# A change to a kernel

A Trainium2 kernel in raw Bass. Each change is traced through the code before it is run; then its result is given, and at the end why.

## The inputs

From the reference program:

~~~python
D_MODEL = 2048
BATCH = 1
SEQ = 256
DEPTH = 1
CHUNK = 64
Q_BLOCK = 128
SB_HEADS = 8
SB_HEAD_DIM = 128
SB_WIDTH = SB_HEADS * SB_HEAD_DIM
SGU_GROUPS = 8
SGU_GROUP_DIM = 128
SGU_WIDTH = SGU_GROUPS * SGU_GROUP_DIM
SGU_LEN = 128
D_FF = 4 * D_MODEL
IN_COLS = 3 * SB_WIDTH + 2 * SGU_WIDTH + 2 * D_MODEL
EPS = 1e-6
GRID_W = 64
CTX_LEN = 256
D_MIX = D_MODEL
HEAD_DIM = 128
NA_WIDTH = D_MIX // 2
NA_HEADS = NA_WIDTH // HEAD_DIM
NA_KH = 8
NA_KW = 16
FN_WIDTH = D_MIX // 4
FN_GROUPS = 4
FN_GROUP_DIM = FN_WIDTH // FN_GROUPS
HY_WIDTH = D_MIX - NA_WIDTH - FN_WIDTH
HY_ORDER = 2
HY_BANDS = 16
HY_EMB = 1 + 2 * HY_BANDS
HY_FILTER_HIDDEN = 64
HY_FAST_DECAY = 0.3
HY_SLOW_DECAY = 1.5
HY_TARGET = 1e-2
HY_MIN_DECAY = math.log(HY_TARGET) / HY_SLOW_DECAY
HY_MAX_DECAY = math.log(HY_TARGET) / HY_FAST_DECAY
CONV_W = 3
D_FF_2 = 11 * D_MODEL // 4
D_IN = 3 * NA_WIDTH + FN_WIDTH + (HY_ORDER + 1) * HY_WIDTH
N_MOD = 6
_drawn_inputs = setup_inputs
def setup_inputs(seed=0):
    out = dict(first_inputs(seed))
    for name, value in second_inputs(seed + 1).items():
        if name != "x":
            out[name + "_2"] = value
    return out
def setup_inputs(seed=0):
    import zlib
    import numpy as np
    out = dict(_drawn_inputs(seed))
    spreads = {}
    factors = {'g_q': 7.911,
     'g_k': 7.71,
     'sgu_ln_g': 3.755,
     'sgu_ln_b': 8.0,
     'b_spatial': 3.613,
     'ada_b_2': 3.287,
     'norm1_g_2': 8.0,
     'norm2_g_2': 8.0,
     'na_rpb_2': 64.0,
     'hy_conv_b_2': 33.996,
     'hy_b1_2': 8.0,
     'hy_b2_2': 8.0,
     'hy_freq_2': 8.0,
     'hy_bias_2': 8.0,
     'mix_norm_g_2': 29.558,
     'ffn_conv_b_2': 23.864,
     'final_norm_g_2': 7.538}
    for name, (base, spread) in spreads.items():
        noise = np.random.default_rng([zlib.crc32(name.encode()), seed]).standard_normal(out[name].shape)
        drawn = base * np.exp(spread * noise) if base else spread * noise
        out[name] = jnp.asarray(drawn.astype(out[name].dtype))
    for name, factor in factors.items():
        out[name] = (out[name] * factor).astype(out[name].dtype)
    return out
~~~

## The kernel

This version passes the check below. Parts that the changes do not touch are left out, as marked.

~~~python
import math
import numpy as np
import concourse.bass as bass
from concourse import mybir
from contextlib import ExitStack
P = 128
T = 256
TT = T // P
D = 2048
KC = D // P
NB = 512
FT = NB // P
SLOTS = 4
HEADS = 8
DH = 128
CHUNK = 64
GRID_W, NA_KH, NA_KW = 64, 8, 16
ROWS = T // GRID_W
FNG = 4
HW = 512
HT = HW // P
D_FF1, D_FF2 = 8192, 5632
STEPS1, STEPS2 = D_FF1 // NB, D_FF2 // NB
N_MOD = 6
# ... lines 25 to 28 left out
COLS = {}
# ... lines 30 to 33 left out
    COLS[_name] = (_n, _w)
    _n += _w
NCOLS = _n
# ... lines 37 to 44 left out
C_IN2 = C_FF1_TAIL + 3 * SLOTS
C_OUT2 = C_IN2 + 10 * SLOTS
# ... lines 47 to 51 left out
Q_IN2 = Q_FF1_TAIL + 9
# ... lines 53 to 61 left out
ADA_GROUPS = N_MOD * KC // FT
# ... lines 63 to 67 left out
T_BIAS, T_ATT2 = 17, 21
# ... lines 69 to 72 left out
class Place:
    def __init__(self, base, i=None, per=0):
        self.base, self.i, self.per = base, i, per
    def plus(self, n):
        return Place(self.base + n, self.i, self.per)
    def value(self, mul=1, plus=0):
        v = self.base * mul + plus
        return v if self.i is None else self.i * (self.per * mul) + v
    def turns(self, n, plus=0, mul=1):
        v = (self.base // n + plus) * mul
        return v if self.i is None else self.i * (self.per // n * mul) + v
    def since(self, n):
        return self.i is not None or self.base >= n
    @property
    def slot(self):
        return self.base % 2
class Chain:
    def __init__(self, eng, sem):
        self.eng, self.sem, self.n = eng, sem, 0
    def did(self, ins):
        ins.then_inc(self.sem, 1)
        self.n += 1
# ... lines 95 to 108 left out
def build_program(nc, d, out):
# ... lines 110 to 114 left out
    with ExitStack() as ctx:
        def at(name, shape, offset, dt=f32):
            return nc.alloc_sbuf_tensor_at(name, shape, dt, offset=base + offset)
        def sem(name):
            return ctx.enter_context(nc.semaphore(name))
        K = 1024
# ... lines 121 to 130 left out
        CON = 128 * K + 288
        cols = at("cols", [P, NCOLS], CON)
# ... lines 133 to 143 left out
        AR = small + 5664
# ... lines 145 to 170 left out
        t1 = 112 * K + 192
# ... lines 172 to 190 left out
        q2 = at("q2", [P, HEADS, T], AR)
        k2 = at("k2", [P, HEADS, T], AR + 8 * K)
        v2 = at("v2", [P, TT, 1024], AR + 16 * K)
        kc2 = at("kc2", [P, HEADS, T], AR + 24 * K)
        vc2 = at("vc2", [P, TT, 1024], AR + 32 * K)
        CH = at("CH", [P, KC, T], AR + 40 * K, f32r)
        CL = at("CL", [P, KC, T], AR + 56 * K, f32r)
        bia = at("bia", [P, TT, HEADS * ROWS, GRID_W], AR + 40 * K)
        hyC = at("hyC", [P, 12, T], AR + 56 * K)
        fX = at("fX", [P, TT, 512], AR + 68 * K)
        fY = at("fY", [P, FNG, T], AR + 68 * K)
        S2 = at("S2", [P, 2, 2 * T], t1)
# ... lines 203 to 211 stand in the diff
        YS = at("YS", [P, 4, HW], AR + 48 * K)
# ... lines 213 to 225 stand in the diff
        fT = [at("fT0", [P, TT, HT, P], AR + 40 * K), at("fT1", [P, TT, HT, P], t1 + 4 * K)]
        PS = ctx.enter_context(nc.psum_tensor("PS", [P, 8, 512], f32))
        def acc_ws(s):
            return PS[:, 2 * s:2 * s + 2, :].rearrange("p b (h t) -> p (b h) t", t=T)
        def acc_as(s):
            return PS[:, 2 * s:2 * s + 2, :]
        def bank(n):
            return PS[:, n, :]
        def ctx_as(n):
            return PS[:, 4 + 2 * (n % 2):6 + 2 * (n % 2), :]
# ... lines 236 to 247 left out
        acc_free = [sem("acc_free0"), sem("acc_free1")]
# ... lines 249 to 257 left out
        ada_acc = sem("ada_acc")
        ada_sum = sem("ada_sum")
        act_own = sem("act_own")
        dve_own = sem("dve_own")
        names = (
            "cols_in mats_in eps_set ln_in cx_in bias_in four_in e_in mlp_in mlp3_in gi_in outs norm_sq norm_sum "
            "norm_rt last_x idle_set in_sq norm_h ctx_sq qk_sqd qk_sum qk_rt q_done z_done zs_done zneg_done l_done lk_done cum_done "
# ... lines 265 to 271 stand in the diff
        block = ctx.enter_context(nc.Block())
        @block.sync
        def _(sp):
            def load(c, src):
                if c.since(SLOTS):
                    sp.wait_ge(hi_done, c.value(2, -6))
                    sp.wait_ge(lo_done, c.value(2, -6))
                sp.dma_start(RAW[:, c.base % SLOTS], src).then_inc(raw_in[c.base % SLOTS], 16)
# ... lines 280 to 288 left out
            def load_x(n):
                sp.dma_start(X[:, 4 * n:4 * n + 4, :], xq[n]).then_inc(x_in[n], 16)
            sp.dma_start(cols[:, :], d["cols"]).then_inc(sm["cols_in"], 16)
            load_x(0)
            def load_piece1(c):
                a, n = divmod(c - T_ADA, S_ADA)
                if 0 <= a < ADA_GATE and n in ADA_AT[a]:
                    n = ADA_AT[a].index(n)
                    order = 8 * a + n
                    if order >= 2:
                        sp.wait_ge(ada1_acc, 4 * order - 4)
                    if a == 5:
                        sp.wait_ge(sm["s_done"], 4)
# ... lines 302 to 304 left out
            for c in range(C_FF1):
# ... lines 306 to 314 left out
                if c == 0:
                    sp.dma_start(RAW[:, 0, 0:HF], src[:, 0:HF, :]).then_inc(w_first, 16)
                    sp.dma_start(RAW[:, 0, HF:FT], src[:, HF:FT, :]).then_inc(raw_in[0], 16)
# ... lines 318 to 322 left out
                if c == 2:
                    load_x(3)
                    sp.dma_start(mats[:, :, :], d["mats"]).then_inc(sm["mats_in"], 16)
                if c == 7:
                    for dst, name in ((lng[:, :], "ln_g"), (lnb[:, :], "ln_b"),
                                      (bsp[:, :, :], "b_sp"), (wsp[:, :, :], "w_sp")):
                        sp.dma_start(dst, d[name]).then_inc(sm["ln_in"], 16)
                load_piece1(c - 2)
            def load_piece(a, n, order):
                if order.since(2):
                    sp.wait_ge(ada_acc, order.value(2, -2))
# ... lines 334 to 348 left out
            sp.wait_ge(pe_half, 2 * C_FF1)
            sp.dma_start(CX[:, :, :], d["ctx"].rearrange("(k p) t -> p k t", p=P)).then_inc(sm["cx_in"], 16)
            ff1_step(Place(0), True)
            ff1_step(Place(1))
            with sp.Fori(0, FF1_ITERS) as i:
                ff1_step(Place(2, i, 2))
                ff1_step(Place(3, i, 2))
            for s in range(3 * SLOTS):
                g, r = divmod(s, SLOTS)
                load(Place(C_FF1_TAIL + s), cut(w_ff1, r, (STEPS1 - 1) * NB) if g == 0 else
                     w_ff2[STEPS1 - 3 + g][:, :, r * NB:(r + 1) * NB])
                if s < 2:
                    load_piece(Place(ADA_GROUPS - 3), s + 6, Place(8 * (STEPS1 - 2) + s - 2))
                for n in range(16):
                    if ADA_TAIL[n] == s - 1:
# ... lines 364 to 388 stand in the diff
                out2_load(t)
            def ff2_step(j):
                c, _ = ff2_place(j)
                wide(c, w_up, j.value(NB, NB))
                wide(c.plus(SLOTS), w_up, j.value(NB, D_FF2 + NB))
                down(c.plus(2 * SLOTS), w_down, j)
            wide(Place(C_FF2), w_up, 0)
# ... lines 396 to 401 left out
            for n in range(4):
                sp.wait_ge(sm["norm_h"], QUARTERS[N_LAST] + n + 1)
                sp.dma_start(out.rearrange("(k p) t -> p k t", p=P)[:, 4 * n:4 * n + 4, :],
                             NT[:, 4 * n:4 * n + 4, :]).then_inc(sm["outs"], 16)
            sp.wait_ge(sm["outs"], 64)
        @block.scalar
        def _(act):
            own = Chain(act, act_own)
            A = nc.scalar.activation
            def logs_and_exps():
                act.preload_act_table_set("natural_log_exp_and_others")
            def high_half(c, h):
                if c.i is None and c.base == 0:
                    act.wait_ge(raw_in[0] if h else w_first, 16)
                elif h == 0:
                    act.wait_ge(raw_in[c.base % SLOTS], c.turns(SLOTS, 1, 16))
# ... lines 418 to 420 left out
                A(WH[:, c.base % 2, hs], RAW[:, c.base % SLOTS, hs], ACT.Copy).then_inc(hi_done, 1)
            def high(c):
                high_half(c, 0)
                high_half(c, 1)
            def done(c):
                act.wait_ge(pe_half, c.value(2, 2))
            def evac(c, q, dst, fn, ws=True, scale=1.0):
                done(c)
                A(dst, acc_ws(q.slot) if ws else acc_as(q.slot), fn, scale=scale).then_inc(acc_free[q.slot], 1)
# ... lines 430 to 451 left out
            def last_squares(dst, q, before):
                for k in range(4):
                    if k < 3:
                        act.wait_ge(sm["last_x"], before + k + 1)
                    else:
                        act.wait_ge(acc_free[q.slot], q.turns(2, 1))
                    A(dst[:, 12 + k, :], X[:, 12 + k, :], ACT.Square).then_inc(sm["norm_sq"], 1)
# ... lines 459 to 503 left out
            for n in (2, 3):
                A(NT[:, 4 * n:4 * n + 4, :], X[:, 4 * n:4 * n + 4, :], ACT.Square).then_inc(sm["in_sq"], 1)
# ... lines 506 to 543 left out
            def attention_step(h, t):
                if t == 1:
# ... lines 546 to 548 left out
                    A(zs[:, :], bank(4)[:, 0:384], ACT.Copy, scale=SCALE).then_inc(sm["zs_done"], 1)
# ... lines 550 to 552 left out
                    A(zneg[:, :], zneg[:, :], ACT.Ln, bias=1.0).then_inc(sm["l_done"], 1)
# ... lines 554 to 558 left out
                if t == 5:
                    act.wait_ge(sm["pv_done"], h + 1)
                    A(qT[:, h, :], bank(5)[:, 0:T], ACT.Copy).then_inc(sm["o_done"], 1)
            def branch_high(n):
                done(Place(C_OAB - 4 + n))
                if n == 0:
                    act.wait_ge(sm["o_done"], HEADS)
                    act.wait_ge(sm["s_done"], 4)
                split_high(XH, (qT if n < 2 else uT)[:, 4 * (n % 2):4 * (n % 2) + 4, :], n)
            def residual_high(n):
                q = Place(Q_OUT1 + n)
                act.wait_ge(acc_free[q.slot], q.turns(2, 1))
                gain_high("g_ff", n)
            for c in range(6, C_OAB):
# ... lines 573 to 582 left out
                if T_QK <= c < T_QK + 16 and (c - T_QK) % 4 == 0:
                    n = (c - T_QK) // 4
                    q = Place(n)
                    act.wait_ge(acc_free[q.slot], q.turns(2, 1))
# ... lines 587 to 629 left out
            def hidden_high(q, j):
                act.wait_ge(acc_free[q.slot], q.turns(2, 1))
                if j.since(1):
                    act.wait_ge(sm["hid_lo"], j.value())
                A(HH[:, j.base % 2], FR[:, :, :], ACT.Square).then_inc(sm["hid_hi"], 1)
                A(FQ[:, :, :], FR[:, :, :], ACT.Square).then_inc(sm["relu_sq"], 1)
            def context_norm(step, s):
                if step == 0 and 1 <= s < 5:
# ... lines 638 to 640 left out
                    A(CSQ[:, 4 * n:4 * n + 4, :], CX[:, 4 * n:4 * n + 4, :], ACT.Square).then_inc(sm["ctx_sq"], 1)
# ... lines 642 to 668 left out
            def project2_out(n):
                c, q = Place(C_IN2 + 4 * n + 3), Place(Q_IN2 + n)
                t4 = slice(4 * (n % 2), 4 * (n % 2) + 4)
                c5 = slice((n % 2) * NB, (n % 2 + 1) * NB)
                if n < 2:
                    evac(c, q, k2[:, t4, :], ACT.Copy)
                    A(kc2[:, t4, :], ctx_ws(n), ACT.Copy).then_inc(sm["ctx_free"], 1)
                elif n < 4:
                    evac(c, q, v2[:, :, c5], ACT.Copy, ws=False)
                    A(vc2[:, :, c5], ctx_as(n), ACT.Copy).then_inc(sm["ctx_free"], 1)
                elif n < 6:
                    evac(c, q, q2[:, t4, :], ACT.Copy, scale=SCALE)
                elif n == 6:
                    evac(c, q, fX[:, :, :], ACT.Copy, ws=False)
            def attention2_step(t):
                u = t - T_ATT2 - 2
                if 0 <= u < 2 * HEADS:
                    b = u % 2
                    act.wait_ge(sm["sm_done"], u + 1)
                    if u >= 2:
                        act.wait_ge(sm["tp_done"], u - 1)
                    A(P2[:, b, :], S2[:, b, :], ACT.Exp, bias=smx[:, b, 0:1],
                      accum_out=smx[:, b, 1:2]).then_inc(sm["exp_done"], 1)
                u = t - T_ATT2 - 6
                if 0 <= u < 2 * HEADS and u % 2:
# ... lines 694 to 710 stand in the diff
                    A(hdn1[:, :], sr[0:64, 0, :], ACT.Sin).then_inc(sm["mlp_sin"], 1)
# ... lines 712 to 717 stand in the diff
                    .then_inc(sm["fq_done"], 1)
            def fourier_ends():
                act.wait_ge(sm["fq_done"], 2)
                A(fY[:, :, 0:T:P], fQ[:, :, 0:T:P], ACT.Copy).then_inc(sm["fy_ends"], 1)
            def spectrum(n):
                act.wait_ge(sm["ks_ps"], n + 1)
                A(KS[:, n // 4, n % 4, :], bank(n % 2), ACT.Copy).then_inc(sm["ks_done"], 1)
            def to_tokens(o):
                for t in range(TT):
                    act.wait_ge(sm["zt_ps"], TT * o + t + 1)
                    A(zt[:, t, :], bank(2 + t), ACT.Copy).then_inc(sm["zt_done"], 1)
            def group_high(norm, n):
                act.wait_ge(sm["norm_h"], QUARTERS[norm] + n - {N_A: 0, N_F: 2, N_H: 3}[norm] + 1)
                split_high(XH, SM[:, 4 * n:4 * n + 4, :], n)
# ... lines 732 to 750 stand in the diff
            for n in range(4):
                spectrum(n)
            group_high(N_A, 0)
            group_high(N_A, 1)
            for n in range(4, 8):
                spectrum(n)
            root(N_F, 512)
            to_tokens(1)
            group_high(N_F, 2)
            high(Place(C_OUT2 + 2))
            high(Place(C_OUT2 + 3))
# ... lines 762 to 768 left out
            def hidden_gate(c, q, j):
# ... lines 770 to 772 left out
                A(GS[:, :, :], acc_ws(q.slot), ACT.Copy).then_inc(acc_free[q.slot], 1)
# ... lines 774 to 776 left out
            def hidden_high2(q, j):
                act.wait_ge(acc_free[q.slot], q.turns(2, 1))
                A(HH[:, j.base % 2], FQ[:, :, :], ACT.Copy).then_inc(sm["hid_hi"], 1)
# ... lines 780 to 807 left out
        def _(dve):
            own = Chain(dve, dve_own)
            V = nc.vector
            stt, tt, ts = V.scalar_tensor_tensor, V.tensor_tensor, V.tensor_scalar
# ... lines 812 to 819 left out
            def low(c):
                low_half(c, 0)
                low_half(c, 1)
            def done(c):
                dve.wait_ge(pe_half, c.value(2, 2))
            def settled(ins):
                own.did(ins)
                own.settle()
            def quarter(x, n):
                return x[:, 4 * n:4 * n + 4, :]
            def folded(dst, n):
                k = 4 * n
                settled(tt(dst[:, k:k + 2, :], dst[:, k:k + 2, :], dst[:, k + 2:k + 4, :], ALU.add))
                tt(dst[:, k, :], dst[:, k, :], dst[:, k + 1, :], ALU.add).then_inc(sm["norm_sq"], 1)
# ... lines 834 to 837 left out
            def add_squares(dst, n, part):
                settled(tt(quarter(dst, 0), quarter(dst, 0), quarter(dst, n), ALU.add))
                if part:
                    folded(dst, 0)
# ... lines 842 to 940 left out
            def scaled_out(g):
                done(Place(4 * g + 3))
                tt(quarter(qT, g), acc_ws(g), rt_in[:, :].unsqueeze(1).to_broadcast([P, FT, T]), ALU.mult)\
                    .then_inc(acc_free[g], 1)
# ... lines 945 to 1004 left out
            def mod_out(a):
                dve.wait_ge(sm["mt_done"], a.value(1, 1))
                n = a.value(FT)
                for v in range(2 if a.i is None and a.base < ADA_GATE else 1):
                    dst = mod[:, n:n + FT, v] if a.i is None else mod[:, bass.ds(n, FT), v]
                    ins = V.reduce_sum(dst, bank(column_bank(a) + v).rearrange("p (f c) -> p f c", c=P), AX.X)
                ins.then_inc(sm["mod_done"], 1)
# ... lines 1012 to 1086 left out
            def residual(g):
                q = Place(Q_OUT1 + g)
                done(Place(C_OUT1 + 4 * g + 3))
                tt(quarter(X, g), acc_ws(q.slot), quarter(X, g), ALU.add).then_inc(acc_free[q.slot], 1)
            def residual_squares(c0, q0, g, residual):
                residual(g)
                q = Place(q0 + g)
                dve.wait_ge(acc_free[q.slot], q.turns(2, 1))
# ... lines 1095 to 1116 left out
            def relu_scaled(c, q, j):
# ... lines 1118 to 1121 left out
                stt(FR[:, :, :], acc_ws(q.slot), 0.0, rt_ff1.unsqueeze(1).to_broadcast([P, FT, T]), ALU.max, ALU.mult)\
                    .then_inc(acc_free[q.slot], 1)
# ... lines 1124 to 1129 left out
            def down_out(q, c, s):
                done(c)
                tt(quarter(X, s), acc_ws(q.slot), quarter(X, s), ALU.add).then_inc(acc_free[q.slot], 1)
# ... lines 1133 to 1135 left out
            def add_ada_bias(n0, n1):
                dve.wait_ge(sm["mod_done"], n1 // FT)
                for a in range(2 if n0 == 0 else 1):
                    own.did(tt(mod[:, n0:n1, a], mod[:, n0:n1, a], col("ada_b", n0, n1 - n0), ALU.add))
                own.settle()
# ... lines 1141 to 1154 left out
            def add_piece(a, n, order):
                dve.wait_ge(ada_in[order.base % 2], order.turns(2, 1, 16))
# ... lines 1157 to 1165 left out
                if n == 7:
                    dve.wait_ge(ada_acc, order.value(2, 2))
                    acc = adac[:, a.base % 2, :, :]
                    tt(acc[:, 0, :], acc[:, 0, :], acc[:, 1, :], ALU.add).then_inc(ada_sum, 1)
# ... lines 1170 to 1193 left out
            def complete(q, n, part):
                dve.wait_ge(acc_free[q.slot], q.turns(2, 1))
# ... lines 1196 to 1229 left out
            def attention2_step(t):
                u = t - T_ATT2 - 1
                if 0 <= u < 2 * HEADS:
                    b, h, tile = u % 2, u // 2, u % 2
                    dve.wait_ge(sm["sc_done"], u + 1)
                    if u >= 2:
                        dve.wait_ge(sm["exp_done"], u - 1)
                    if u == 0:
                        dve.wait_ge(sm["bias_in"], 16)
                    own.did(tt(S2[:, b, 0:T].rearrange("p (r c) -> p r c", c=GRID_W),
                               bank(4 + b)[:, 0:T].rearrange("p (r c) -> p r c", c=GRID_W),
                               bia[:, tile, ROWS * h:ROWS * h + ROWS, :], ALU.add))
                    own.did(V.tensor_copy(S2[:, b, T:2 * T], bank(4 + b)[:, T:2 * T]))
                    own.settle()
                    settled(V.reduce_max(smx[:, b, 3:4], S2[:, b, :], AX.X))
                    ts(smx[:, b, 0:1], smx[:, b, 3:4], -1.0, None, ALU.mult).then_inc(sm["sm_done"], 1)
                u = t - T_ATT2 - 2
                if 0 <= u < 2 * HEADS:
                    b = u % 2
                    dve.wait_ge(sm["exp_done"], u + 1)
                    settled(V.reciprocal(smx[:, b, 2:3], smx[:, b, 1:2]))
                    ts(P2[:, b, :], P2[:, b, :], smx[:, b, 2:3], None, ALU.mult).then_inc(sm["pn_done"], 1)
                u = t - T_ATT2 - 4
                if 0 <= u < 2 * HEADS:
                    h, tile = u // 2, u % 2
                    dve.wait_ge(sm["tp_done"], u + 1)
                    if h >= 2:
                        dve.wait_ge(sm["pv2_done"], h - 1)
                    V.tensor_copy(PT[:, h % 2, :, tile * P:(tile + 1) * P],
                                  bank(6).rearrange("p (k q) -> p k q", q=P)).then_inc(sm["pt_done"], 1)
            def short_conv(m, tap):
                q = Place(Q_IN2 + 7 + m)
                src = acc_ws(q.slot)
                done(Place(C_IN2 + 4 * (7 + m) + 3))
                for k in range(4):
                    n = 4 * m + k
                    w = col("hy_w", 12 * (1, 0, 2)[tap] + n)
                    if tap == 0:
                        ins = ts(hyC[:, n, :], src[:, k, :], w, col("hy_b", n), ALU.mult, ALU.add)
                    elif tap == 1:
                        ins = stt(hyC[:, n, 1:T], src[:, k, 0:T - 1], w, hyC[:, n, 1:T], ALU.mult, ALU.add)
                    else:
                        ins = stt(hyC[:, n, 0:T - 1], src[:, k, 1:T], w, hyC[:, n, 0:T - 1], ALU.mult, ALU.add)
                if tap < 2:
# ... lines 1274 to 1287 stand in the diff
            def sine_argument(n):
# ... lines 1289 to 1328 stand in the diff
                    dve.wait_ge(sm["hf_done"], n)
                b = 4 + 2 * (n % 2)
                ins = tt(hSD[:, o, :, t, :], PS[:, b:b + 2, :], dec[:, t, :].unsqueeze(1).to_broadcast([P, 2, HW]),
                         ALU.mult)
                if t == 0:
# ... lines 1334 to 1339 stand in the diff
                dve.wait_ge(sm["ks_done"], 4 * o + 4)
                dve.wait_ge(sm["hf_done"], 4)
                if o:
                    dve.wait_ge(sm["ys_done"], o)
                    dve.wait_ge(sm["fold_done"], o + 1)
                re, im = PS[:, 4:6, :], PS[:, 6:8, :]
                own.did(tt(pp[:, 0], re, KS[:, o, 0:2, :], ALU.mult))
                own.did(tt(pp[:, 1], im, KS[:, o, 2:4, :], ALU.mult))
                own.settle()
                settled(tt(YS[:, 0:2, :], pp[:, 0], pp[:, 1], ALU.subtract))
# ... lines 1350 to 1352 left out
                tt(YS[:, 2:4, :], pp[:, 0], pp[:, 1], ALU.add).then_inc(sm["ys_done"], 1)
            def gated_output(o):
                dve.wait_ge(sm["ys_done"], o + 1)
# ... lines 1356 to 1368 left out
                dve.wait_ge(sm["yi_ps"], o + 1)
# ... lines 1370 to 1373 left out
                if o == 0:
# ... lines 1375 to 1378 left out
                    tt(fT[1][:, 1], zT2[:, 0], zT2[:, 1], ALU.subtract).then_inc(sm["fold_done"], 1)
                else:
                    own.did(tt(gate[:, :, 0:P], tmp[:, 0], gate[:, :, 0:P], ALU.mult))
                    tt(gate[:, :, P:T], tmp[:, 1, :, P - 1::-1], gate[:, :, P:T], ALU.mult).then_inc(sm["hz_done"], 1)
# ... lines 1383 to 1387 left out
            dve.wait_ge(sm["fy_done"], 1)
# ... lines 1389 to 1397 left out
            dve.wait_ge(sm["zf_ps"], 2)
# ... lines 1399 to 1403 left out
            dve.wait_ge(sm["hz_done"], 1)
# ... lines 1405 to 1411 left out
            def residual2(g):
# ... lines 1413 to 1419 left out
                ins.then_inc(acc_free[q.slot], 1)
# ... lines 1421 to 1430 left out
            def gate_conv(q, j, s):
                w = lambda n, k: cw[:, 4 * k + n:4 * k + n + 1]
                if s == 0:
                    c0 = j.value(4 * FT, COLS["ff_w"][0])
                    src = cols[:, c0:c0 + 4 * FT] if j.i is None else cols[:, bass.ds(c0, 4 * FT)]
                    V.tensor_copy(cw[:, :], src).then_inc(sm["cw_done"], 1)
                    dve.wait_ge(acc_free[q.slot], q.turns(2, 1))
                    dve.wait_ge(sm["cw_done"], j.value(1, 1))
                    for k in range(FT):
                        ins = ts(CV[:, k, :], GS[:, k, :], w(1, k), w(3, k), ALU.mult, ALU.add)
                    ins.then_inc(sm["conv_a"], 1)
                if s == 1:
                    dve.wait_ge(sm["conv_a"], j.value(1, 1))
                    for k in range(FT):
                        ins = stt(CV[:, k, 1:T], GS[:, k, 0:T - 1], w(0, k), CV[:, k, 1:T], ALU.mult, ALU.add)
                    ins.then_inc(sm["conv_b"], 1)
                if s == 2:
                    dve.wait_ge(sm["conv_b"], j.value(1, 1))
# ... lines 1449 to 1451 left out
            def gated(q, c, j):
# ... lines 1453 to 1455 left out
                tt(FQ[:, :, :], acc_ws(q.slot), CV[:, :, :], ALU.mult).then_inc(acc_free[q.slot], 1)
            def down_out2(q, c, s, last=False):
# ... lines 1458 to 1463 left out
                ins.then_inc(acc_free[q.slot], 1)
# ... lines 1465 to 1507 left out
        def _(pe):
            MM = nc.tensor.matmul
# ... lines 1510 to 1513 left out
            def use(q):
                if q.since(2):
                    pe.wait_ge(acc_free[q.slot], q.turns(2))
# ... lines 1517 to 1589 left out
            def spatial_gating(n):
                pe.wait_ge(sm["mix_done"], TT + 1)
# ... lines 1592 to 1606 left out
            def attention_step(h, t):
# ... lines 1608 to 1615 left out
                if t == 2:
# ... lines 1617 to 1620 left out
                    MM(bank(5)[:, P:T], ones, lk[:, T:384], start=False, stop=True).then_inc(sm["cum_done"], 1)
                if t == 4:
                    pe.wait_ge(sm["am_done"], h + 1)
                    if h == 0:
                        for n in range(2):
                            pe.wait_ge(acc_free[n], 3)
# ... lines 1627 to 1699 left out
            def beside_context(n, s):
                if s == 0 and n >= 2:
                    pe.wait_ge(sm["ctx_free"], n - 1)
                if s == 0 and n == 1:
                    pe.wait_ge(sm["norm_rt"], N_MIX_IN + 1)
                    pe.wait_ge(sm["mod_done"], ADA_GROUPS)
# ... lines 1706 to 1715 left out
            def attention2_step(t):
                u = t - T_ATT2
                if 0 <= u < 2 * HEADS:
                    b, h, tile = u % 2, u // 2, u % 2
                    if u >= 2:
                        pe.wait_ge(sm["sm_done"], u - 1)
                    elif u == 0:
                        pe.wait_ge(sm["ctx_free"], 4)
                    if u % 8 == 0:
                        q = Place(Q_IN2 + 4 + u // 8)
                        pe.wait_ge(acc_free[q.slot], q.turns(2, 1))
                    qs = q2[:, h, tile * P:(tile + 1) * P]
                    MM(bank(4 + b)[:, 0:T], qs, k2[:, h, :], start=True, stop=True)
                    MM(bank(4 + b)[:, T:2 * T], qs, kc2[:, h, :], start=True, stop=True).then_inc(sm["sc_done"], 1)
                u = t - T_ATT2 - 5
# ... lines 1731 to 1736 stand in the diff
                    for k in range(4):
                        ins = MM(bank(7)[:, 0:T], (v2 if k < 2 else vc2)[:, k % 2, c], PT[:, h % 2, k, :],
                                 start=k == 0, stop=k == 3)
                    ins.then_inc(sm["pv2_done"], 1)
                u = t - T_ATT2 - 3
                if 0 <= u < 2 * HEADS:
                    b = u % 2
                    pe.wait_ge(sm["pn_done"], u + 1)
                    if u >= 1:
                        pe.wait_ge(sm["pt_done"], u)
                    for k in range(4):
                        ins = nc.tensor.transpose(bank(6)[:, k * P:(k + 1) * P], P2[:, b, k * P:(k + 1) * P], ident)
                    ins.then_inc(sm["tp_done"], 1)
            pe.wait_ge(x_lo, 4 * E_CTX + 4)
            beside_context(0, 0)
            norm_sum(N_MIX_IN, SQ)
            beside_context(0, 1)
            for t in range(10 * SLOTS):
                n, s = divmod(t, SLOTS)
                if t == 2:
# ... lines 1757 to 1762 stand in the diff
            def fourier_tokens(n):
                if n >= 2:
                    pe.wait_ge(sm["fu_done"], n - 1)
                for t in range(TT):
# ... lines 1767 to 1785 stand in the diff
                pe.wait_ge(sm["fu_done"], n + 1)
                for m in range(2):
                    t = slice(0, P + 1) if m == 0 else slice(P + 1, T)
                    c0 = n % 2 * T
                    ins = MM(bank(6 + n // 2)[:, c0 + t.start:c0 + t.stop], fcd[:, m, :], fU[:, n, t],
                             start=True, stop=True)
                if n % 2:
                    ins.then_inc(sm["fy_ps"], 1)
            def to_tokens(o):
                pe.wait_ge(sm["fold_done"], o + 1)
                for t in range(TT):
# ... lines 1797 to 1812 stand in the diff
                if n >= 2:
                    pe.wait_ge(sm["ks_done"], n - 1)
                for t in range(TT):
                    ins = MM(bank(n % 2), Ef[:, 4 * t + m, :], hSD[:, o, m // 2, t, :],
                             start=t == 0, stop=t == 1)
                ins.then_inc(sm["ks_ps"], 1)
            def forward(o):
                pe.wait_ge(sm["zt_done"], TT * (o + 1))
                if o == 0:
                    pe.wait_ge(sm["hf_done"], 4)
                for w in range(4):
                    ins = MM(bank(4 + w), Ef[:, 8 + w, :], zt[:, w // 2, :], start=True, stop=True)
                ins.then_inc(sm["zf_ps"], 1)
            def inverse(o):
                pe.wait_ge(sm["ys_done"], o + 1)
                for k in range(HT):
                    for w in range(4):
                        ins = MM(bank(2 + 2 * o + w // 2)[:, k * P:(k + 1) * P], YS[:, w, k * P:(k + 1) * P],
                                 Gi[:, w, :], start=w % 2 == 0, stop=w % 2 == 1)
                ins.then_inc(sm["yi_ps"], 1)
# ... lines 1833 to 1848 stand in the diff
            for n in range(1, 4):
                spectrum(n)
            forward(0)
            for n in range(4, 8):
                spectrum(n)
            pe.wait_ge(sm["ks_done"], 7)
            norm_sum(N_F, SM)
# ... lines 1856 to 1869 left out
            pe.wait_ge(sm["hz_done"], 1)
# ... lines 1871 to 1922 left out
def lay_out(v):
# ... lines 1924 to 1934 left out
    parts = dict(g_mix=columns(v["g_mix"]), g_q=columns(v["g_q"]), g_k=columns(v["g_k"]), g_ff=columns(v["g_ff"]),
# ... lines 1936 to 1939 left out
                 mlp=twice(np.stack([v["hy_b1_2"][0], v["hy_b2_2"][0], v["hy_freq_2"][0]], 1)))
# ... lines 1941 to 1947 left out
    rows = [[[NA_KH - 1 + r - (2 * t + half) for r in range(ROWS)] for t in range(TT)] for half in range(2)]
# ... lines 1949 to 1968 left out
~~~

## The check

Each version is built for the chip and then run in the instruction-level simulator with its race detector on. The run must end, and the outputs must be finite and agree with the reference within bounds. A version can fail by a data race, a semaphore race, a deadlock, NaN or inf, wrong values, a read of memory that it has not written, or a refusal by the build. The simulator fills memory that was never written with NaN and refuses most reads of bytes that still belong to an earlier tile. The race detector takes semaphore waits and drains, with what follows from them, as order. Queue order serves between TensorE's matmuls and transposes, except in the row-tile case below; on another engine it does not order a compute instruction's write after an earlier compute instruction's read, whatever the distance. It also counts as data races, when nothing orders them, two engines on one PSUM bank and 32-partition quadrant, reads included; two matmuls from different row tiles of one tiling mode into one bank and quadrant; and two Pool instructions in which different Q7 cores both read or both write the same 16 partitions, the cores being counted from each operand's start partition. A wait on an engine's compute instruction covers its earlier compute instructions. Most reads of SBUF or PSUM bytes last written under another tensor's name are refused, padding included.

## Change 1, to the kernel above

~~~diff
--- before.py
+++ after.py
@@ -203,9 +203,9 @@
         P2 = at("P2", [P, 2, 2 * T], t1 + 4 * K)
         PT = at("PT", [P, 2, 4, T], t1 + 8 * K)
         SM = at("SM", [P, KC, T], AR + 8 * K)
-        fcl = at("fcl", [P, TT, T], 80 * K + 192)
-        fcd = at("fcd", [P, 2, P], 84 * K + 192)
-        fU = at("fU", [P, FNG, T], 88 * K + 192)
+        fcl = at("fcl", [P, TT, T], 100 * K + 192)
+        fcd = at("fcd", [P, 2, P], 102 * K + 192)
+        fU = at("fU", [P, FNG, T], t1)
         fQ = at("fQ", [P, FNG, T], t1 + 8 * K)
         KS = at("KS", [P, 2, 4, HW], AR + 24 * K)
         zt = at("zt", [P, TT, HW], AR + 44 * K)
@@ -213,13 +213,13 @@
         hSD = at("hSD", [P, 2, 2, TT, HW], 80 * K + 192)
         dec = at("dec", [P, TT, HW], 96 * K + 192)
         Ef = at("Ef", [P, 12, P], 104 * K + 192)
-        pz = at("pz", [33, T], 85 * K + 192)
-        w1h = at("w1h", [33, 64], 86 * K + 192)
-        w2h = at("w2h", [64, 2, 64], 86 * K + 192 + 512)
-        w3h = at("w3h", [P, 2, HW], t1)
-        hdn1 = at("hdn1", [64, T], AR + 52 * K)
-        hdn2 = at("hdn2", [P, 2, T], AR + 53 * K)
+        pz = at("pz", [33, T], AR + 8 * K)
+        w1h = at("w1h", [33, 64], AR + 9 * K)
+        w2h = at("w2h", [64, 2, 64], AR + 9 * K + 512)
+        hdn1 = at("hdn1", [64, T], AR + 10 * K)
         sr = at("sr", [P, 2, T], AR + 24 * K)
+        hdn2 = at("hdn2", [P, 2, T], AR + 26 * K)
+        w3h = at("w3h", [P, 2, HW], AR + 28 * K)
         pp = at("pp", [P, 2, 2, HW], t1)
         zT2 = at("zT2", [P, TT, HT, P], t1 + 8 * K)
         Gi = at("Gi", [P, 4, P], t1 + 12 * K)
@@ -265,7 +265,7 @@
             "la_done a_done am_done pv_done o_done ln_var ln_root mix_done sgu_ps s_done b_free merged csig_done "
             "csil_done mt_done mod_done relu_sq hid_hi hid_lo ctx_free sc_done sm_done exp_done "
             "pn_done tp_done pt_done pv2_done a2_done fu_ps fu_done fy_ps fq_done fy_ends fy_done mlp_ps mlp_arg mlp_sin hf_ps "
-            "hf_done fold_done ks_ps ks_done zt_ps zt_done zf_ps ys_done yi_ps hz_done mix_sq cw_done conv_a conv_b "
+            "hf_done fold_done ks_ps ks_done zt_ps zt_done zf_ps ys_done yi_ps hz_done mix_sq dec_in cw_done conv_a conv_b "
             "conv_done gelu_done").split()
         sm = {n: sem(n) for n in names}
         HF = FT // 2
@@ -364,25 +364,28 @@
                         load_piece(Place(ADA_GROUPS - 2 + n // 8), n % 8, Place(8 * (STEPS1 - 2) + n))
             for n, n0 in enumerate(IN2_COLS):
                 wide(Place(C_IN2 + 4 * n), w_in2, n0)
+                if n == 6:
+                    sp.wait_ge(sm["sc_done"], 4)
+                    sp.dma_start(pz[:, :], d["pz"]).then_inc(sm["mlp_in"], 16)
+                    sp.dma_start(w1h[:, :], d["hy_w1"]).then_inc(sm["mlp_in"], 16)
+                    for m in range(2):
+                        sp.dma_start(w2h[:, m, :], d["hy_w2"]).then_inc(sm["mlp_in"], 16)
             def out2_load(t):
                 g, r = OUT2_ORDER[t]
                 load(Place(C_OUT2 + t), cut(w_out2, r, g * NB))
-            for t in range(SLOTS):
+            out2_load(0)
+            sp.wait_ge(sm["sc_done"], 2 * HEADS)
+            w3 = d["hy_w3"].rearrange("p (o m n) -> m p o n", m=2, n=HW)
+            for m in range(2):
+                sp.dma_start(w3h[64 * m:64 * m + 64, :, :], w3[m]).then_inc(sm["mlp3_in"], 16)
+            for t in range(1, SLOTS):
                 out2_load(t)
             sp.wait_ge(pe_half, 2 * (C_OUT2 - 2))
-            sp.dma_start(pz[:, :], d["pz"]).then_inc(sm["mlp_in"], 16)
-            sp.dma_start(w1h[:, :], d["hy_w1"]).then_inc(sm["mlp_in"], 16)
-            for m in range(2):
-                sp.dma_start(w2h[:, m, :], d["hy_w2"]).then_inc(sm["mlp_in"], 16)
             sp.dma_start(fcl[:, :, :], d["fcl"]).then_inc(sm["four_in"], 16)
             sp.dma_start(fcd[:, :, :], d["fcd"]).then_inc(sm["four_in"], 16)
             sp.wait_ge(pe_half, 2 * C_OUT2)
-            sp.dma_start(dec[:, :, :], d["dec"]).then_inc(sm["e_in"], 16)
+            sp.dma_start(dec[:, :, :], d["dec"]).then_inc(sm["dec_in"], 16)
             sp.dma_start(Ef[:, :, :], d["ef"]).then_inc(sm["e_in"], 16)
-            sp.wait_ge(sm["tp_done"], 2 * HEADS)
-            w3 = d["hy_w3"].rearrange("p (o m n) -> m p o n", m=2, n=HW)
-            for m in range(2):
-                sp.dma_start(w3h[64 * m:64 * m + 64, :, :], w3[m]).then_inc(sm["mlp3_in"], 16)
             sp.wait_ge(sm["pv2_done"], HEADS)
             sp.dma_start(Gi[:, :, :], d["gi"]).then_inc(sm["gi_in"], 16)
             for t in range(SLOTS, 4 * SLOTS):
@@ -694,17 +697,6 @@
                     h = u // 2
                     act.wait_ge(sm["pv2_done"], h + 1)
                     A(q2[:, h, :], bank(7)[:, 0:T], ACT.Copy).then_inc(sm["a2_done"], 1)
-            for t in range(4, 10 * SLOTS):
-                high(Place(C_IN2 + t))
-                if t % 4 == 1 and t < 33:
-                    project2_out((t - 5) // 4)
-                if t == T_BIAS:
-                    done(Place(C_IN2 + 15))
-                    act.dma_start(bia[:, :, :, :], d["bias"]).then_inc(sm["bias_in"], 16)
-                attention2_step(t)
-            def fourier_tokens(n):
-                act.wait_ge(sm["fu_ps"], n + 1)
-                A(fU[:, n, :], bank(n % 2)[:, 0:T], ACT.Copy).then_inc(sm["fu_done"], 1)
             def sine(n):
                 act.wait_ge(sm["mlp_arg"], n + 1)
                 if n == 0:
@@ -712,6 +704,27 @@
                 else:
                     A(hdn2[:, 0, :], sr[:, 0, :], ACT.Sin)
                     A(hdn2[:, 1, :], sr[:, 0, :], ACT.Sin, scale=col("mlp", 3)).then_inc(sm["mlp_sin"], 1)
+            def mixed_squares(n):
+                act.wait_ge(sm["a2_done"], 4 * n + 4)
+                A(SM[:, 4 * n:4 * n + 4, :], q2[:, 4 * n:4 * n + 4, :], ACT.Square).then_inc(sm["mix_sq"], 1)
+            for t in range(4, 10 * SLOTS):
+                if t == T_ATT2:
+                    logs_and_exps()
+                high(Place(C_IN2 + t))
+                if t % 4 == 1 and t < 33:
+                    project2_out((t - 5) // 4)
+                if t == T_BIAS:
+                    done(Place(C_IN2 + 15))
+                    act.dma_start(bia[:, :, :, :], d["bias"]).then_inc(sm["bias_in"], 16)
+                if t in (30, 35):
+                    sine(t // 35)
+                    logs_and_exps()
+                if t == 37:
+                    mixed_squares(0)
+                attention2_step(t)
+            def fourier_tokens(n):
+                act.wait_ge(sm["fu_ps"], n + 1)
+                A(fU[:, n, :], bank(n % 2)[:, 0:T], ACT.Copy).then_inc(sm["fu_done"], 1)
             def fourier_channels(n):
                 act.wait_ge(sm["fy_ps"], n + 1)
                 A(fQ[:, 2 * n:2 * n + 2, :], bank(6 + n).rearrange("p (g t) -> p g t", t=T), ACT.Copy)\
@@ -732,19 +745,12 @@
             high(Place(C_OUT2))
             for t in (40, 41, 42):
                 attention2_step(t)
-            act.wait_ge(sm["a2_done"], HEADS)
-            for n in range(2):
-                A(SM[:, 4 * n:4 * n + 4, :], q2[:, 4 * n:4 * n + 4, :], ACT.Square).then_inc(sm["mix_sq"], 1)
-            fourier_tokens(0)
-            sine(0)
-            fourier_tokens(1)
-            fourier_tokens(2)
-            fourier_tokens(3)
+            mixed_squares(1)
+            for n in range(FNG):
+                fourier_tokens(n)
             fourier_channels(0)
-            sine(1)
             fourier_channels(1)
             fourier_ends()
-            logs_and_exps()
             root(N_A, 1024)
             to_tokens(0)
             high(Place(C_OUT2 + 1))
@@ -1274,14 +1280,6 @@
                     settled(ins)
                 else:
                     ins.then_inc(acc_free[q.slot], 1)
-            for t in range(4, 10 * SLOTS):
-                low(Place(C_IN2 + t))
-                if t == 4:
-                    mod_out(Place(ADA_GROUPS - 1))
-                    add_ada_bias(2 * KC, N_MOD * KC)
-                attention2_step(t)
-                if t >= 33 and (t - 33) % 4 < 3:
-                    short_conv((t - 33) // 4, (t - 33) % 4)
             C1, C2 = 6.28125, 0.0019340515136718750
             C3 = 2 * math.pi - C1 - C2
             ROUND = 1.5 * 2 ** 23
@@ -1289,40 +1287,26 @@
                 dve.wait_ge(sm["mlp_ps"], n + 1)
                 if n:
                     dve.wait_ge(sm["mlp_sin"], 1)
-                else:
-                    dve.wait_ge(sm["sm_done"], 2 * HEADS)
                 rows = slice(0, P if n else 64)
                 a, r = sr[rows, 0, :], sr[rows, 1, :]
-                settled(ts(a, bank(4)[rows, 0:T], cols[rows, COLS["mlp"][0] + n:COLS["mlp"][0] + n + 1],
+                settled(ts(a, bank(7)[rows, T:2 * T], cols[rows, COLS["mlp"][0] + n:COLS["mlp"][0] + n + 1],
                            cols[rows, COLS["mlp"][0] + 2:COLS["mlp"][0] + 3], ALU.add, ALU.mult))
                 settled(ts(r, a, 1 / (2 * math.pi), ROUND, ALU.mult, ALU.add))
                 settled(ts(r, r, ROUND, None, ALU.subtract))
                 for c in (C1, C2, C3):
                     settled(stt(a, r, -c, a, ALU.mult, ALU.add))
                 ts(a, a, 3.1415925, -3.1415925, ALU.min, ALU.max).then_inc(sm["mlp_arg"], 1)
-            low(Place(C_OUT2))
-            attention2_step(40)
-            dve.wait_ge(sm["sm_done"], 2 * HEADS)
-            done_conv = Place(Q_IN2 + 7)
-            dve.wait_ge(acc_free[done_conv.slot], done_conv.turns(2, 1))
-            near, far = hyC[:, 0:HT, 0:P], hyC[:, 0:HT, T - 1:P - 1:-1]
-            own.did(tt(fT[0][:, 0], near, far, ALU.add))
-            tt(fT[0][:, 1], near, far, ALU.subtract).then_inc(sm["fold_done"], 1)
-            sine_argument(0)
-            short_conv(2, 0)
-            short_conv(2, 1)
-            sine_argument(1)
-            short_conv(2, 2)
-            dve.wait_ge(sm["mix_sq"], 2)
-            add_squares(SM, 1, True)
-            dve.wait_ge(sm["fq_done"], 2)
-            parts = PS[:, 6:8, :].rearrange("p b (g t) -> p (b g) t", t=T)
-            tt(fY[:, :, 1:P], parts[:, :, 1:P], fQ[:, :, P + 1:T], ALU.add)
-            tt(fY[:, :, P + 1:T], parts[:, :, P - 1:0:-1], fQ[:, :, T - 1:P:-1], ALU.subtract)\
-                .then_inc(sm["fy_done"], 1)
-            dve.wait_ge(sm["e_in"], 32)
-            dve.wait_ge(sm["fu_done"], FNG)
-            for n in range(4):
+            for t in range(4, 10 * SLOTS):
+                low(Place(C_IN2 + t))
+                if t == 4:
+                    mod_out(Place(ADA_GROUPS - 1))
+                    add_ada_bias(2 * KC, N_MOD * KC)
+                if t in (29, 33):
+                    sine_argument(t // 33)
+                attention2_step(t)
+                if t >= 33 and (t - 33) % 4 < 3:
+                    short_conv((t - 33) // 4, (t - 33) % 4)
+            def filtered(n):
                 o, t = n // 2, n % 2
                 dve.wait_ge(sm["hf_ps"], n + 1)
                 if n:
@@ -1334,6 +1318,28 @@
                     settled(ins)
                     ins = tt(hSD[0:1, o, 0, 0, :], hSD[0:1, o, 0, 0, :], hSD[0:1, o, 1, 0, :], ALU.add)
                 ins.then_inc(sm["hf_done"], 1)
+            low(Place(C_OUT2))
+            attention2_step(40)
+            dve.wait_ge(sm["sm_done"], 2 * HEADS)
+            done_conv = Place(Q_IN2 + 7)
+            dve.wait_ge(acc_free[done_conv.slot], done_conv.turns(2, 1))
+            near, far = hyC[:, 0:HT, 0:P], hyC[:, 0:HT, T - 1:P - 1:-1]
+            own.did(tt(fT[0][:, 0], near, far, ALU.add))
+            tt(fT[0][:, 1], near, far, ALU.subtract).then_inc(sm["fold_done"], 1)
+            short_conv(2, 0)
+            short_conv(2, 1)
+            dve.wait_ge(sm["dec_in"], 16)
+            filtered(0)
+            short_conv(2, 2)
+            dve.wait_ge(sm["mix_sq"], 2)
+            add_squares(SM, 1, True)
+            dve.wait_ge(sm["fq_done"], 2)
+            parts = PS[:, 6:8, :].rearrange("p b (g t) -> p (b g) t", t=T)
+            tt(fY[:, :, 1:P], parts[:, :, 1:P], fQ[:, :, P + 1:T], ALU.add)
+            tt(fY[:, :, P + 1:T], parts[:, :, P - 1:0:-1], fQ[:, :, T - 1:P:-1], ALU.subtract)\
+                .then_inc(sm["fy_done"], 1)
+            for n in range(1, 4):
+                filtered(n)
             low(Place(C_OUT2 + 1))
             def products(o):
                 dve.wait_ge(sm["zf_ps"], o + 1)
@@ -1731,6 +1737,8 @@
                 if 0 <= u < 2 * HEADS and u % 2:
                     h = u // 2
                     pe.wait_ge(sm["pt_done"], u + 1)
+                    if t in (29, 33):
+                        pe.wait_ge(sm["mlp_arg"], t // 33 + 1)
                     if h:
                         pe.wait_ge(sm["a2_done"], h)
                     c = slice(h * DH, (h + 1) * DH)
@@ -1757,6 +1765,14 @@
                     sum_columns(Place(ADA_GROUPS - 1))
                 if 2 <= t < 4 * SLOTS:
                     beside_context(n, s)
+                if t == 28:
+                    pe.wait_ge(sm["mlp_in"], 64)
+                    pe.wait_ge(sm["a2_done"], 1)
+                    MM(bank(7)[0:64, T:2 * T], w1h[:, :], pz[:, :], start=True, stop=True).then_inc(sm["mlp_ps"], 1)
+                if t == 32:
+                    pe.wait_ge(sm["mlp_sin"], 1)
+                    pe.wait_ge(sm["a2_done"], 3)
+                    MM(bank(7)[:, T:2 * T], w2h[:, :, :], hdn1[:, :], start=True, stop=True).then_inc(sm["mlp_ps"], 1)
                 attention2_step(t)
                 wide(Place(C_IN2 + t), Place(Q_IN2 + n), s, tok if n in (2, 3, 6) else ws,
                      E_NORM3 if n == 0 else None)
@@ -1767,19 +1783,27 @@
                     ins = MM(bank(n % 2)[:, 0:T], fX[:, t, n * P:(n + 1) * P], fcl[:, t, :],
                              start=t == 0, stop=t == 1)
                 ins.then_inc(sm["fu_ps"], 1)
+            def filters(n):
+                o, t = n // 2, n % 2
+                if n == 1:
+                    pe.wait_ge(sm["fy_done"], 1)
+                if n >= 2:
+                    pe.wait_ge(sm["hf_done"], n - 1)
+                for m in range(2):
+                    ins = MM(bank(4 + 2 * (n % 2) + m), hdn2[:, m, t * P:(t + 1) * P], w3h[:, o, :],
+                             start=True, stop=True)
+                ins.then_inc(sm["hf_ps"], 1)
             for t in (40, 41):
                 attention2_step(t)
-            pe.wait_ge(sm["mlp_in"], 64)
-            pe.wait_ge(sm["sm_done"], 2 * HEADS)
-            MM(bank(4)[0:64, 0:T], w1h[:, :], pz[:, :], start=True, stop=True).then_inc(sm["mlp_ps"], 1)
             pe.wait_ge(sm["four_in"], 32)
             pe.wait_ge(acc_free[0], Q_OUT2 // 2)
-            fourier_tokens(0)
-            fourier_tokens(1)
-            fourier_tokens(2)
-            pe.wait_ge(sm["mlp_sin"], 1)
-            MM(bank(4)[:, 0:T], w2h[:, :, :], hdn1[:, :], start=True, stop=True).then_inc(sm["mlp_ps"], 1)
-            fourier_tokens(3)
+            for n in range(FNG):
+                fourier_tokens(n)
+                if n == 1:
+                    pe.wait_ge(sm["sm_done"], 2 * HEADS)
+                    pe.wait_ge(sm["mlp_sin"], 2)
+                    pe.wait_ge(sm["mlp3_in"], 32)
+                    filters(0)
             pe.wait_ge(sm["pt_done"], 2 * HEADS)
             pe.wait_ge(sm["a2_done"], HEADS)
             for n in range(FNG):
@@ -1797,16 +1821,6 @@
                     for k in range(HT):
                         ins = nc.tensor.transpose(bank(2 + t)[:, k * P:(k + 1) * P], fT[o][:, t, k, :], ident)
                     ins.then_inc(sm["zt_ps"], 1)
-            def filters(n):
-                o, t = n // 2, n % 2
-                if n == 1:
-                    pe.wait_ge(sm["fy_done"], 1)
-                if n >= 2:
-                    pe.wait_ge(sm["hf_done"], n - 1)
-                for m in range(2):
-                    ins = MM(bank(4 + 2 * (n % 2) + m), hdn2[:, m, t * P:(t + 1) * P], w3h[:, o, :],
-                             start=True, stop=True)
-                ins.then_inc(sm["hf_ps"], 1)
             def spectrum(n):
                 o, m = n // 4, n % 4
                 pe.wait_ge(sm["hf_done"], 2 * o + 2)
@@ -1833,16 +1847,13 @@
             def out2(t, early=False):
                 g, r = OUT2_ORDER[t]
                 wide(Place(C_OUT2 + t), Place(Q_OUT2 + g), r, e=E_OUT2 if early else None)
-            pe.wait_ge(sm["mlp_sin"], 2)
-            pe.wait_ge(sm["mlp3_in"], 32)
-            filters(0)
             filters(1)
             pe.wait_ge(sm["fu_done"], FNG)
             norm_sum(N_A, SM)
             pe.wait_ge(acc_free[1], Q_OUT2 // 2)
             to_tokens(0)
             filters(2)
-            pe.wait_ge(sm["e_in"], 32)
+            pe.wait_ge(sm["e_in"], 16)
             spectrum(0)
             filters(3)
             pe.wait_ge(sm["norm_rt"], N_A + 1)
~~~

### Trace

1. The diff, hunk by hunk.
   - Layout: fcl to 100K+192, fcd to 102K+192, fU to t1. pz, w1h, w2h and hdn1 go to AR+8K..11K, and hdn2 and w3h to AR+26K..32K. sr is unchanged.
   - A new semaphore, dec_in.
   - Sync: the pz/w1h/w2h loads move after `sc_done` 4, the w3h load after `sc_done` 16, and dec signals dec_in.
   - Scalar: sines at t=30 and 35, table preloads, and the squares split into t=37 and a tail.
   - Vector: `sine_argument` at t=29 and 33 on bank 7; `filtered(0)` moves forward; the waits on `e_in` 32 and `fu_done` are removed.
   - Tensor: MLP matmuls at t=28 and 32 into bank 7 columns 256..511, `mlp_arg` waits at t=29 and 33, `filters(0)` between the fourier_tokens, and `e_in` 16.

2. Does the pz/w1h/w2h load overwrite live k2? k2 uses 1 KiB per head from AR+8K. pz (1 KiB) is head 0; w1h (256 B at 9K) and w2h (512 B at 9.5K) are head 1. Scores use u=t-21 and heads 0 and 1 are u=0..3, so `sc_done` 4 comes at t=24 after both are read. Sync has already loaded chunks up to t=27, so the tensor queue can reach t=24. The scores for u=3 need only `sm_done` 2. No cycle forms.

3. Is bank 7 clean at t=28? The attention output of head 0 is matmul u=t-26=1, t=27. The scalar engine copies it at its own t=28 (u=t-27=1) and signals `a2_done` 1. The tensor queue waits `a2_done` 1 and `mlp_in` 64 (four DMAs of 16, the full total). The scalar step 28 needs `sm_done` 6 (vector t=27), `tp_done` 4 (tensor t=27) and `pv2_done` 1 (tensor t=27). All precede tensor t=28, so it cannot lock. The MLP matmul has start=True with head 0's group closed. The Trainium skill's PSUM page says such a matmul clears written bits over the whole bank but not the data, so no partial sum is lost.

4. Can the head 1 output matmul at t=29 collide with the vector read of bank 7? `if t in (29, 33): pe.wait_ge(sm["mlp_arg"], t // 33 + 1)` gives 1 at t=29, with u=3 odd, so the line is reached. Vector step 29 needs `low` of chunk 29 and `mlp_ps` 1, neither behind tensor t=29's output. The scalar read of the same bank waits `pv2_done` 2, hence comes after. At t=33 u=7 is odd and the value is 2. The matmul at t=32 waits `a2_done` 3, which scalar step 32 gives after `pv2_done` 3 from tensor t=31, and `mlp_sin` 1 from scalar t=30. PSUM use closes at both visits.

5. Buffers of the MLP. sr (AR+24K..26K) is kc2 heads 0 and 1. The vector engine has waited `sc_done` 7 by t=28, beyond the 4 needed. hdn1 (AR+10K) is k2 head 2, scored at u=4,5; `mlp_arg` 1 reaches the scalar engine behind those waits. hdn2 is kc2 heads 2 and 3, scored by u=7, and is written at t=35 behind `mlp_arg` 2. The second argument rewrites sr only after `mlp_sin` 1. w3h (4 KiB) is kc2 heads 4..7, and `sc_done` 16 (t=36) covers them. Sync has issued chunk t=40 by then and only needs chunk 36 converted. Each of these tensors is filled under its own name before its read.

6. Does the square at t=37 damage anything? SM quarter 0 is AR+8K..12K, over pz, w1h, w2h, hdn1 and k2 heads 0..3. `sine(1)` at t=35 waited `mlp_arg` 2, which follows `mlp_ps` 2, so both matmuls have read their inputs. `a2_done` 4 is the scalar engine's own count from t=34, so it is reachable. Quarter 1 waits `a2_done` 8, signalled at step 42. `mix_sq` still totals 2.

7. KS is AR+24K..40K, over sr, hdn2 and w3h. KS[0,0] covers sr only. KS[0,1] (hdn2) and KS[0,2..3] (w3h) are written after `ks_ps` 2 and later. The tensor order is spectrum(0), filters(3), then spectrum(1..3), and a wait on a tensor instruction covers the earlier ones. filters(3) has therefore finished reading.

8. fcl (2 KiB) and fcd (1 KiB) occupy 100K..103K+192, between dec (96K..100K) and Ef (104K..110K). The owner in the projection is in lines left out. The printed layout leaves 32 KiB between 80K and 112K, fitting two 16 KiB operand halves. The old loads sat in 80K..88K, the first two quarters of one half, and 100K..104K would be quarter 1 of the other. `pe_half` 2*(C_OUT2-2) covers chunk t=37, the last to use quarter 1. The later group_high writes over hSD fit this reading.

9. fU at t1 is S2's 4 KiB. The last Exp of S2 is scalar t=38, a read followed by a write on one non-tensor engine. The transpose at t=39 waits `pn_done` 16, which follows `exp_done` 16, and fu_ps comes after it; the scalar engine waits fu_ps before writing. pp overlays fU, but the vector engine has waited `fq_done` 2.

10. Can `filtered(0)` before `short_conv(2, 2)` deadlock? The tensor queue waits `acc_free[0]` at Q_OUT2//2 before fourier_tokens(0), and filters(0) is behind it. If that wait needed the release of `short_conv(2, 2)`, this would be a cycle. The old order had `sine_argument(1)` before `short_conv(2, 2)`, and its matmul after fourier_tokens(2), behind the same wait. It would have hung the same way, so the wait does not need that release. Slot 0's last release is short_conv(1,2), t=39. The wait on `acc_free[1]` comes later. No hang.

11. `filtered(0)` writes hSD (80K..96K). `dec_in` 16 follows `pe_half` 2*C_OUT2, so the projection is finished with that area. Banks 4 and 5 are released by `sm_done` 16 before filters(0). The dropped `fu_done` wait guarded fU inside hSD, and fU is no longer there; the dropped `e_in` 32 splits into dec_in 16 and e_in 16, one DMA each. filters(1) waits `fy_done`, filters(2) waits `hf_done` 1.

12. Table switches: Exp follows each sine after `logs_and_exps()`, and root comes after the t=35 preload with only copies, squares and Exps between. Values are unchanged.

13. The riskiest access is the MLP's use of bank 7 between attention outputs, closed by the `a2_done` waits at t=28 and 32 and the `mlp_arg` waits at t=29 and 33. Next is fcl's new place, whose owner is not printed but fits the wait. No fault is found, so the forecast is a pass.

Verdict before the run: it passes the check (chance of passing: 85 in 100).

### Result

The version passed the check. It also gave the right result on a Trainium2 chip.

## Why change 1 passed

A near version failed with a data race:

~~~text
PsumBankConflict: PSUM bank conflict (core 0): PE WRITE(PS) and the earlier Activation READ(PS) both use PSUM bank 7, partitions 0-31, and nothing orders them: the earlier instruction is Activation instruction #744 and engine PE is only synchronized with Activation instructions through #740.
Prior Instruction I-3106 : ACT Activation wait:S[pv2_done]>=1 out=[dt.float32@q2_105_set:[[2048, 128], [1, 256]]] in=[dt.float32@PS_set+3584:[[4096, 128], [1, 256]], 0, 1, 0] func=ActivationFunctionType.Copy  update:S[a2_done]++1
[cut]
~~~

From that version to this one:

~~~diff
--- before.py
+++ after.py
@@ -1768,7 +1768,9 @@
                 if t == 28:
                     pe.wait_ge(sm["mlp_in"], 64)
+                    pe.wait_ge(sm["a2_done"], 1)
                     MM(bank(7)[0:64, T:2 * T], w1h[:, :], pz[:, :], start=True, stop=True).then_inc(sm["mlp_ps"], 1)
                 if t == 32:
                     pe.wait_ge(sm["mlp_sin"], 1)
+                    pe.wait_ge(sm["a2_done"], 3)
                     MM(bank(7)[:, T:2 * T], w2h[:, :, :], hdn1[:, :], start=True, stop=True).then_inc(sm["mlp_ps"], 1)
                 attention2_step(t)
~~~

The easiest place to break is PSUM bank 7. The head 0 output is copied by `A(q2[:, h, :], bank(7)[:, 0:T], ACT.Copy)` at scalar step 28, behind `pv2_done` 1. TensorE reaches its first MLP matmul, into `bank(7)[0:64, T:2 * T]`, in the same step. The columns differ, but the check's rule counts two engines on one bank and 32-partition quadrant, and the PSUM page says disjoint columns still collide.

`pe.wait_ge(sm["a2_done"], 1)` puts the copy first. Without it the near version stopped there: the message names a PE write and Activation #744, which waits `pv2_done>=1` and raises `a2_done`, on bank 7, partitions 0-31. `mlp_in` counts only loads and does not order that scalar read.

At t=32 `a2_done` 3 does the same for head 2; without it TensorE would have known only `a2_done` 2, from t=31. That second pair was not run on its own. The opposite side is held by `mlp_arg` 1 and 2 before the output matmuls at t=29 and 33, since VectorE reads the same bank.

The trace in hindsight. The forecast was right. Steps 3 and 4 decided it: `a2_done` 1 and 3 precede the MLP matmuls, and `mlp_arg` 1 and 2 precede the next output matmuls. Recounting gives t=27 and 28 for head 0, t=31 and 32 for head 2, and odd u=3 and u=7 at t=29 and 33. Step 3 spoke of written bits and the copy's order; the near run shows that the bank conflict is what the wait prevents.

Step 8 rested on left-out lines: the owner of 100K..103K and "the last to use quarter 1" were inferred. The passing run supports safe placement there without confirming that layout. Step 10 derived from the old order that there is no hang, soundly; the result agrees.

To carry over. When a matmul is moved into the unused columns of a PSUM bank that another engine still evacuates, check for a wait that covers that evacuation before it, and a wait that covers the new result's reader before the bank's next matmul.
